# A change to a kernel

A Trainium2 kernel in raw Bass. Each change is traced through the code before it is run; then its result is given, and at the end why.

## The inputs

From the reference program:

~~~python
D_MODEL = 1024
BATCH = 1
SEQ = 256
DEPTH = 1
DEC_BATCH = 8
DEC_SEQ = 16
PAST_LEN = 128
CHUNK = 64
D_MIX = D_MODEL
D_RET = D_MIX // 2
D_CONV = D_MIX - D_RET
N_RET_HEADS = 4
HEAD_DIM = D_RET // N_RET_HEADS
CONV_W = 3
N_EXPERTS = 32
TOP_K = 4
D_FF = D_MODEL
SWIGLU_LIMIT = 7.0
SWIGLU_ALPHA = 1.702
ROPE_BASE = 10000.0
LN_EPS = 1e-5
GN_EPS = 1e-5
MOE_BLOCK = 128
DEEPNORM_ALPHA = (2.0 * DEPTH) ** 0.25
DEEPNORM_BETA = (8.0 * DEPTH) ** -0.25
D_IN_PROJ = 4 * D_RET + 3 * D_CONV
kernel_name = "hybrid_retention_shortconv_moe_step"
_drawn_inputs = setup_inputs
def setup_inputs(seed: int = 0) -> dict:
    key = jax.random.key(seed)
    ks = jax.random.split(key, 24)
    f32 = jnp.float32
    nrm = lambda k, shape, scale: jax.random.normal(k, shape, f32) * scale
    return {
        "x_prompt": nrm(ks[0], (BATCH, SEQ, D_MODEL), 1.0),
        "x_sample": nrm(ks[1], (DEC_BATCH, DEC_SEQ, D_MODEL), 1.0),
        "state_retention": nrm(ks[2], (DEPTH, DEC_BATCH, N_RET_HEADS, HEAD_DIM, HEAD_DIM), 0.3),
        "state_conv": nrm(ks[3], (DEPTH, DEC_BATCH, CONV_W - 1, D_CONV), 1.0),
        "w_in": nrm(ks[4], (DEPTH, D_MODEL, D_IN_PROJ), D_MODEL ** -0.5),
        "beta_ret": 1.0 + nrm(ks[5], (DEPTH, D_RET), 0.02),
        "beta_conv": 1.0 + nrm(ks[6], (DEPTH, D_CONV), 0.02),
        "conv_w": nrm(ks[7], (DEPTH, CONV_W, D_CONV), CONV_W ** -0.5),
        "conv_b": nrm(ks[8], (DEPTH, D_CONV), 0.02),
        "w_out": nrm(ks[9], (DEPTH, D_MIX, D_MODEL), D_MIX ** -0.5 * DEEPNORM_BETA),
        "ln1_g": 1.0 + nrm(ks[10], (DEPTH, D_MODEL), 0.02),
        "ln1_b": nrm(ks[11], (DEPTH, D_MODEL), 0.02),
        "w_router": nrm(ks[12], (DEPTH, D_MODEL, N_EXPERTS), D_MODEL ** -0.5),
        "b_router": nrm(ks[13], (DEPTH, N_EXPERTS), 0.01),
        "w_gu": nrm(ks[14], (DEPTH, N_EXPERTS, D_MODEL, 2 * D_FF), D_MODEL ** -0.5),
        "b_gu": nrm(ks[15], (DEPTH, N_EXPERTS, 2 * D_FF), 0.01),
        "w_down": nrm(ks[16], (DEPTH, N_EXPERTS, D_FF, D_MODEL), D_FF ** -0.5 * DEEPNORM_BETA),
        "b_down": nrm(ks[17], (DEPTH, N_EXPERTS, D_MODEL), 0.01),
        "ln2_g": 1.0 + nrm(ks[18], (DEPTH, D_MODEL), 0.02),
        "ln2_b": nrm(ks[19], (DEPTH, D_MODEL), 0.02),
    }
def setup_inputs(seed=0):
    import zlib
    import numpy as np
    out = dict(_drawn_inputs(seed))
    spreads = {}
    factors = {'beta_ret': 4.618,
     'beta_conv': 3.648,
     'conv_b': 3.727,
     'b_router': 3.477,
     'b_gu': 8.0,
     'b_down': 8.0,
     'ln2_g': 2.895,
     'ln2_b': 2.841}
    for name, (base, spread) in spreads.items():
        noise = np.random.default_rng([zlib.crc32(name.encode()), seed]).standard_normal(out[name].shape)
        drawn = base * np.exp(spread * noise) if base else spread * noise
        out[name] = __import__('jax').numpy.asarray(drawn.astype(out[name].dtype))
    for name, factor in factors.items():
        out[name] = (out[name] * factor).astype(out[name].dtype)
    return out
~~~

## The kernel

This version passes the check below. Parts that the changes do not touch are left out, as marked.

~~~python
import math
from contextlib import ExitStack
import numpy as np
import concourse.bass as bass
from concourse import mybir
F32 = mybir.dt.float32
BF16 = mybir.dt.bfloat16
F32R = mybir.dt.float32r
I32 = mybir.dt.int32
U32 = mybir.dt.uint32
ALU = mybir.AluOpType
ACT = mybir.ActivationFunctionType
# ... lines 13 to 15 left out
SEQ, STREAMS, STEP = 256, 8, 16
PAST = 128
T = SEQ + STREAMS * STEP
NT = T // 128
PT = SEQ // 128
DR = 512
H, HD = 4, 128
# ... lines 23 to 40 left out
IN_COLS = [0, DR, 2 * DR, 3 * DR, 4 * DR + DC, 4 * DR + 2 * DC, 4 * DR]
IN_PIECES = 2 * len(IN_COLS)
PARTS = 2
OUT_PIECES = 4
MIX_PIECES = IN_PIECES + OUT_PIECES
GU_PIECES, DN_PIECES = 8, 4
PAIR_PIECES = 2 * (GU_PIECES + DN_PIECES)
SIDE = tuple(range(WIDE, WIDE + 4))
FIRST_FILLS = PAIR_PIECES - len(SIDE)
OLD_ROOMS = WIDE - RING + 1
CW = SEQ + 2 + STREAMS * (STEP + 2)
ZW = CW - 2
C_ID, C_IOTA, C_TRI, C_BM, C_TRIR, C_EC, C_SEL, C_OV, C_THR, C_HALF = np.cumsum(
    [0, 128, 1 + SLOTS, 128, 8, 96, 1, 32, OV, MORE]).tolist()
C_W = C_HALF + OV // 4
M_COS, M_SIN, M_QD, M_KD = np.cumsum([0, NT * 64, NT * 64, H * STEP]).tolist()
M_W = M_KD + NT * H
def constants():
    c = np.zeros((128, C_W), np.float32)
    p = np.arange(128)
# ... lines 61 to 67 stand in the diff
    c[:, C_OV:C_OV + OV] = np.arange(OV)
    c[:, C_THR:C_THR + MORE] = SLOTS * np.arange(1, MORE + 1)
    c[:, C_HALF:] = 4 * np.arange(OV // 4)
    gamma = 1.0 - 2.0 ** (-5.0 - np.arange(H))
    lg = np.log(gamma)
    m = np.zeros((128, M_W), np.float32)
    pos = np.stack([p, 128 + p, PAST + p % STEP], 1).astype(np.float32)
    inv = (np.float32(10000.0) ** (-np.arange(0, HD, 2, dtype=np.float32) / np.float32(HD))).astype(np.float32)
    ang = (pos[:, :, None] * inv).astype(np.float32)
    m[:, M_COS:M_SIN] = np.cos(ang).reshape(128, -1)
    m[:, M_SIN:M_QD] = np.sin(ang).reshape(128, -1)
    m[:, M_QD:M_KD] = np.exp(lg[:, None] * (np.arange(STEP) + 1.0)).reshape(1, -1)
    scale = HD ** -0.5
    left = np.stack([255 - p, 127 - p, STEP - 1 - p % STEP], 1)
    m[:, M_KD:] = (np.exp(lg * left[:, :, None]) * scale).reshape(128, -1)
    d = np.zeros((128, H, 4, 128))
    diff = p[None, :] - p[:, None]
    same = (p[None, :] // STEP) == (p[:, None] // STEP)
    for h in range(H):
        near = np.where(diff >= 0, np.exp(lg[h] * np.maximum(diff, 0)), 0.0)
# ... lines 88 to 91 left out
    return c, m, (d * scale).reshape(128, H * 512).astype(np.float32), np.exp(lg * STEP)
def build(nc, x_tok, x_t, s_ret, conv_in, w_in, w_out, chan, beta_ret, ln1, ln2, w_router, b_router,
          w_gu, b_gu, w_down, b_down, consts, mconsts, dmask, y_out, retp_out, rets_out, conv_out):
    carry = constants()[3]
    es = ExitStack()
    with es:
        def sb(name, shape, dt=F32, ctx=es):
            return ctx.enter_context(nc.sbuf_tensor(name, shape, dt))
        def sem(name):
            return es.enter_context(nc.semaphore(name))
        with ExitStack() as early:
            w_parts = sb("w_parts", [128, PARTS, 2, PW // 2], F32R, early)
        ring = sb("ring", [128, RING, PW])
        with ExitStack() as early:
            x_lo = sb("x_lo", [128, KC, T], F32R, early)
        xy = sb("xy", [128, NT, D])
        hid = sb("hid", [128, NT, D])
        lnp = sb("lnp", [128, 2, D])
        cst = sb("cst", [128, C_W])
        biasp = sb("biasp", [3 * E, 3 * D], BF16)
        sel_all = sb("sel_all", [3 * E, NB])
        rank_all = sb("rank_all", [128, NT, NB])
        gate_all = sb("gate_all", [128, NT, NB])
        etab = sb("etab", [1, OV], I32)
        ntab = sb("ntab", [1, 2], I32)
        stat = sb("stat", [128, NT, 2, 6])
        mv = sb("mv", [128, NT, 2])
        veps = sb("veps", [128, NT])
        rstd = sb("rstd", [128, NT])
# ... lines 121 to 127 stand in the diff
        xt = sb("xt", [128, KC, T], ctx=mix)
        qkt = sb("qkt", [128, 2 * H, T], ctx=mix)
        qo = sb("qo", [128, NT, DR], ctx=mix)
        gg = sb("gg", [128, NT, DR], ctx=mix)
        vv = sb("vv", [128, NT, DR], ctx=mix)
        zu = sb("zu", [128, CT * (ZW + CW)], ctx=mix)
        st0 = sb("st0", [128, H, STREAMS * HD], ctx=mix)
        kk = sb("kk", [128, NT, DR], ctx=mix)
        tmp = sb("tmp", [128, 2, DR], ctx=mix)
        mcst = sb("mcst", [128, M_W], ctx=mix)
        z = zu[:, 0:CT * ZW].rearrange("p (c n) -> p c n", c=CT)
        u = zu[:, CT * ZW:].rearrange("p (c n) -> p c n", c=CT)
        bias32 = zu[0:3 * E, 0:3 * D]
        chn = sb("chn", [128, CT, 5], ctx=mix)
        btr = sb("btr", [128, H], ctx=mix)
        cin = sb("cin", [128, CT, STREAMS, 2], ctx=mix)
        ust = sb("ust", [128, CT, 2 + 2 * STREAMS], ctx=mix)
        gst = sb("gst", [128, NT, H, 6], ctx=mix)
        gmv = sb("gmv", [128, NT, H, 2], ctx=mix)
        gve = sb("gve", [128, NT, H], ctx=mix)
# ... lines 148 to 154 left out
        room = vv[:, :, :].rearrange("p a b -> p (a b)")
        cut = [0]
        def carve(words):
            cut[0] += words
            assert cut[0] <= NT * DR
# ... lines 160 to 170 left out
        qmask = hflat[:, H * 512:H * 512 + 1024]
        dm = lnp[:, :, :].rearrange("p a b -> p (a b)")
        qT, kT = qkt[:, 0:H, :], qkt[:, H:2 * H, :]
# ... lines 174 to 185 left out
        with ExitStack() as gap:
            over_q = sb("over_q", [128, PW], ctx=gap)
            sb("kept_free", [128, (KC + 2 * H) * T + 2 * NT * DR - (4 * D + 3 * T + SLOTS + 3 * 512) - PW], ctx=gap)
            sb("kept_router", [128, NT * DR], ctx=gap)
# ... lines 190 to 209 left out
        qm_ready, qm_used = sem("qm_ready"), sem("qm_used")
# ... lines 211 to 213 left out
        vm_ready, sts_mm, sts_out = sem("vm_ready"), sem("sts_mm"), sem("sts_out")
# ... lines 215 to 257 left out
        block = es.enter_context(nc.Block())
        @block.sync
        def _(sp):
# ... lines 261 to 277 left out
            def expert_piece(j, ea, eb, dst):
                if j < 2 * GU_PIECES:
                    e, k = (ea, eb)[j // GU_PIECES], (j % GU_PIECES) * 128
                    return sp.dma_start(dst.unsqueeze(1), w_gu[bass.ds(e, 1), k:k + 128, :]
# ... lines 282 to 297 left out
            for j in order:
                if j == SIDE[0]:
                    sp.wait_ge(o_t_out, H)
                elif j == RING:
                    sp.wait_ge(conv_ready, CT)
                elif j == RING + 1:
                    sp.wait_ge(rets_stored[0], 16)
                elif j == RING + 2:
                    sp.wait_ge(rets_stored[1], 16)
                    sp.wait_ge(rets_stored[2], 16)
                elif j == RING + 3:
                    sp.wait_ge(rets_stored[3], 16)
                    sp.wait_ge(retp_stored, 16)
                elif j == SIDE[2]:
# ... lines 312 to 318 left out
                elif g < RING:
                    sp.wait_ge(piece_used, MIX_PIECES - RING + g + 1)
                elif g >= WIDE:
# ... lines 322 to 335 left out
            for t in (1, 0, 2):
                for n in range(2):
# ... lines 338 to 341 left out
                    o = slice(n * 512, (n + 1) * 512)
# ... lines 343 to 346 left out
        def _(pe):
            def products(i, h, tiles, operands, bank_free=None):
                parts = w_parts[:, (2 * i + h) % PARTS, :, :].rearrange("p s (k n) -> p s k n", n=512)
                for n, (x, w) in enumerate(((x_hi, 0), (x_lo, 0), (x_hi, 1))):
# ... lines 351 to 354 left out
                    elif n == 1:
# ... lines 356 to 368 left out
            def proj(group, tiles, done, operands, bank_free=None):
                for i in (2 * group, 2 * group + 1):
                    for h in range(2):
                        for t, mm in products(i, h, tiles, operands, bank_free):
                            if t == tiles - 1:
                                mm.then_inc(piece_used if h else half_used, 1)
                            elif h and i % 2:
                                mm.then_inc(done, 1)
            def tok_proj(group, banks):
                proj(group, NT, tok_mm, lambda t, x, w: (bank[banks[t]][:, :], x[:, t * 128:(t + 1) * 128], w))
# ... lines 379 to 388 left out
            for h in range(2):
                for t, mm in products(1, h, NT, lambda t, x, w: (bank[t][:, :], x[:, t * 128:(t + 1) * 128], w)):
                    if t == NT - 1:
                        mm.then_inc(piece_used if h else half_used, 1)
                    elif h:
# ... lines 394 to 401 left out
            for n, (src, b) in enumerate(((qo, 0), (qo, 1), (qo, 2), (kk, 7), (kk, 6), (kk, 0))):
# ... lines 403 to 408 left out
            def banks_after_g(c):
                if c < NT:
                    pe.wait_ge(g_out, c + 1)
                else:
                    pe.wait_ge(qk_t_out, 5)
            chan_proj(4, banks_after_g)
            pe.wait_ge(qk_t_out, 6)
            for h, b in enumerate((0, 1, 2, 7)):
                pe.matmul(bank[b][:, 0:256], kT[:, h, 0:128], qT[:, h, 0:256], start=True, stop=True)
                pe.matmul(bank[b][:, 256:384], kT[:, h, 128:256], qT[:, h, 128:256], start=True, stop=True)
                pe.matmul(bank[b][:, 384:512], kT[:, h, 256:384], qT[:, h, 256:384], start=True, stop=True)\
                    .then_inc(score_mm, 1)
            pe.wait_ge(c_out, CT)
            chan_proj(5)
            pe.wait_ge(score_out, H)
            pe.wait_ge(st_in, 16 * H)
            for h in range(H):
                o = slice(h * 128, (h + 1) * 128)
                s = scores[:, h, :]
# ... lines 428 to 438 stand in the diff
                o = slice(h * 128, (h + 1) * 128)
                pe.matmul(bank[7][:, o], kk[:, 0, o], vv[:, 0, o], start=True, stop=False)
                mm = pe.matmul(bank[7][:, o], kk[:, 1, o], vv[:, 1, o], start=False, stop=True)
            mm.then_inc(stp_mm, 1)
            pe.wait_ge(u_out, CT)
            chan_proj(6)
            pe.wait_ge(o_ready_m, NT)
            pe.wait_ge(stp_out, 1)
            for h, b in enumerate((0, 1, 2, 7)):
                for t in range(NT):
# ... lines 449 to 462 stand in the diff
            tr_banks = (0, 1)
            def wout(t, n, between={}):
                for c in range(KC):
                    if (t, n) == (0, 0) and c < H:
                        pe.wait_ge(o_t_out, c + 1)
                    if (t, n, c) == (0, 0, H):
                        pe.wait_ge(conv_ready, CT)
                    if c in between:
                        between[c]()
                    w = room(mixer_room(IN_PIECES + c // 2)).rearrange("p (k n) -> p k n", n=D)
                    mm = pe.matmul(bank[mix_banks[t][n]][:, :], qkt[:, c, t * 128:(t + 1) * 128],
                                   w[:, c % 2, n * 512:(n + 1) * 512], start=(c == 0), stop=(c == KC - 1))
                    if (t, n) == (NT - 1, 1) and c % 2 == 1:
                        mm.then_inc(piece_used, 1)
                if (t, n) != (NT - 1, 1):
                    mm.then_inc(mix_mm, 1)
            def transpose_h(t):
                if t:
                    pe.wait_ge(h_t_out, 2 * t)
# ... lines 482 to 498 left out
            def ranks(t):
                for q in range(t):
                    pe.matmul(bank[2][:, t * E:(t + 1) * E], ones, msk[:, q, :], start=(q == 0), stop=False)
                mm = pe.matmul(bank[2][:, t * E:(t + 1) * E], cst[:, C_TRI:C_TRI + 128], msk[:, t, :],
                               start=(t == 0), stop=True)
                mm.then_inc(rank_mm, 1)
            def early_ranks():
                pe.wait_ge(mask_ready, 2)
                ranks(0)
                ranks(1)
            def gather_first(t, chunks):
                for c in chunks:
                    mm = pe.matmul(bank[6 + c // 4][:, (c % 4) * 128:(c % 4 + 1) * 128],
                                   hid[:, t, c * 128:(c + 1) * 128], onehot[:, t, :],
                                   start=(t == 0 and c % 4 == 0), stop=(t == NT - 1), skip_group_check=True)
                    if t == NT - 1 and c % 4 == 3:
                        mm.then_inc(gathered if c == KC - 1 else gathered_low, 1)
            def gate_up_bias(a):
                for n in range(2):
                    for hf in range(2):
                        pe.matmul(bank[2 * a + n][64 * hf:64 * hf + 64, :], sel[:, a, :],
                                  biasp[:, n * FF + hf * 512:n * FF + (hf + 1) * 512], start=True, stop=False)
            wout(0, 0)
            streams(0)
            wout(0, 1)
            streams(1)
            wout(1, 0)
            streams(2)
            wout(1, 1)
            streams(3)
# ... lines 529 to 535 stand in the diff
            pe.wait_ge(first_slots, 1)
            gather_first(0, range(KC))
            gather_first(1, range(5))
            transpose_h(2)
            gather_first(1, range(5, 7))
            logits(2)
            gather_first(1, range(7, KC))
            pe.wait_ge(sel_ready, 1)
            gate_up_bias(0)
            pe.wait_ge(mask_ready, 3)
            ranks(2)
            pe.wait_ge(first_slots, 2)
            gather_first(2, range(KC))
            def count():
                pe.wait_ge(counts_in, 1)
                pe.matmul(bank[4][0:3 * E, 0:1], msk3, ones[:, 0:1], start=True, stop=True).then_inc(cnt_mm, 1)
            def count_before():
                pe.wait_ge(more_ready, 1)
                pe.matmul(bank[4][0:3 * E, 1:2], cst[0:E, C_TRIR:C_TRIR + 96], ovt[0:E, 0:1], start=True, stop=True)
                pe.matmul(bank[4][0:1, 2:3], ovt[0:E, 0:1], ones[0:E, 0:1], start=True, stop=True)\
# ... lines 556 to 565 left out
            def overflow_tables():
# ... lines 567 to 570 left out
                for t in range(NT):
                    o = slice(t * OV, (t + 1) * OV)
# ... lines 573 to 575 left out
                pe.matmul(bank[7][0:1, NT * OV:(NT + 1) * OV], cst[0:E, C_EC:C_EC + 1], oh, start=True, stop=True)\
# ... lines 577 to 702 left out
        def _(act):
            for k in range(4):
                act.dma_start(x_landed[:, k, :], x_t[k * 128:(k + 1) * 128, :]).then_inc(first_in[k], 16)
            act.dma_start(cst[:, :], consts).then_inc(cst_in, 16)
            act.dma_start(mcst[:, :], mconsts).then_inc(mcst_in, 16)
# ... lines 708 to 710 left out
            def load_states(*heads):
                for h in heads:
                    act.dma_start(st0[:, h, :].rearrange("p (b e) -> p b e", b=STREAMS),
# ... lines 714 to 726 left out
            for k in range(KC):
                if k < 4:
                    act.wait_ge(first_in[k], 32)
                elif k == 4:
# ... lines 731 to 750 left out
            act.dma_start(br[:, :], b_router.rearrange("(a n) -> a n", a=1).to_broadcast([128, E]))\
                .then_inc(router_in, 16)
            high_parts(11, 12, 13)
            for t in range(NT):
                tok_done(act, 2, t)
                act.copy(vv[:, t, :], bank[t][:, :]).then_inc(v_out, 1)
# ... lines 757 to 760 left out
            for n, (dst, b) in enumerate(((qT, 0), (qT, 1), (qT, 2), (kT, 7), (kT, 6), (kT, 0))):
# ... lines 762 to 769 left out
                chan_done(act, 4, c)
                act.copy(z[:, c, 0:T], bank[3 + c][:, 0:T]).then_inc(c_out, 1)
            high_parts(*range(21, 26))
            act.wait_ge(score_out, H)
            for n in range(2):
                act.dma_start(lnp[:, n, :], ln1[n:n + 1, :].to_broadcast([128, D])).then_inc(ln1_in, 16)
            act.wait_ge(stp_mm, 1)
            act.wait_ge(qk_t_out, 6)
            act.copy(kk[:, 0, :], bank[7][:, :]).then_inc(stp_out, 1)
            act.wait_ge(stp_out, 1)
            act.dma_start(retp_out.rearrange("h d e -> d h e"), kk[:, 0, :].rearrange("p (h e) -> p h e", h=H))\
                .then_inc(retp_stored, 16)
            act.wait_ge(ust_out, 2)
            act.dma_start(conv_out, ust[:, :, :]).then_inc(conv_stored, 16)
            high_parts(26, 27)
            act.wait_ge(piece_used, IN_PIECES)
            act.dma_start(xy[:, :, :], x_tok.rearrange("(t p) n -> p t n", p=128)).then_inc(x_in, 16)
            act.wait_ge(chan_in, 48)
            for h, b in enumerate((0, 1, 2, 7)):
                act.wait_ge(o_t, h + 1)
# ... lines 790 to 796 stand in the diff
            store_states(1)
            for t in range(NT):
                if t == 0:
                    store_states(2)
                    store_states(3)
                for n in range(2 if t < NT - 1 else 1):
                    act.wait_ge(h_t, 2 * t + n + 1)
                    act.copy(xt[:, 4 * n:4 * n + 4, t * 128:(t + 1) * 128],
                             bank[n][:, :].rearrange("p (k n) -> p k n", k=4)).then_inc(h_t_out, 1)
                act.wait_ge(nm_ready, t + 1)
                act.activation(ex[:, t, :], lg[:, t, :], ACT.Exp, bias=nm1[:, t:t + 1]).then_inc(exp_ready, 1)
            act.wait_ge(gathered_low, 1)
            act.copy(xg[:, 0:4, :].rearrange("p k n -> p (k n)"), bank[6][:, :]).then_inc(xg_ready, 1)
            def copy_gates(n):
                act.wait_ge(gt_mm, n)
                act.copy(gt[:, :], bank[5][:, 0:T]).then_inc(gt_ready, 1)
            def pair(p, first=False, last=False):
                if first:
                    copy_gates(1)
                for a in range(2):
# ... lines 817 to 824 left out
                for a in range(2):
                    act.wait_ge(piece_used, PAIR_PIECES * p + MIX_PIECES + 2 * GU_PIECES + DN_PIECES * (a + 1))
                    if first and a == 0:
                        for n in range(2):
                            act.dma_start(lnp[:, n, :], ln2[n:n + 1, :].to_broadcast([128, D])).then_inc(ln2_in, 16)
# ... lines 830 to 846 left out
                act.activation(xy[:, 0, n * 512:(n + 1) * 512], bank[last_banks[n]][:, :], ACT.Identity,
                               scale=rstd[:, 0:1], bias=shift[:, 0:1]).then_inc(y_scaled, 1)
        @block.gpsimd
        def _(pool):
            pool.memset(minus_half[:, :], -0.5).then_inc(pool_ready, 1)
            pool.wait_ge(pool_ready, 1)
            def low_parts(*halves):
                for n in halves:
                    i, h = n // 2, n % 2
                    pool.wait_ge(w_hi_ready, n - 1)
                    w = room(mixer_room(i))[:, h * (PW // 2):(h + 1) * (PW // 2)]
                    pool.tensor_tensor(w_parts[:, n % PARTS, 1, :], w, w_parts[:, n % PARTS, 0, :].bitcast(F32),
                                       ALU.subtract).then_inc(w_lo_ready, 1)
            low_parts(*range(2, 8))
            pool.wait_ge(x_lo_ready, KC)
            pool.wait_ge(piece_used, 1)
            pool.memset(qmask, 0.0).then_inc(pool_ready, 1)
            low_parts(*range(8, 26))
            for t in range(NT):
                pool.wait_ge(gn_var, t + 1)
# ... lines 867 to 879 stand in the diff
                pool.tensor_tensor(rstd[:, n:n + 1], veps[:, n:n + 1], minus_half[:, 0:1], ALU.pow)\
                    .then_inc(ln_rstd, 1)
# ... lines 882 to 893 stand in the diff
            for n in range(2):
                pool.wait_ge(y_scaled, n + 1)
                o = slice(n * 512, (n + 1) * 512)
                pool.tensor_tensor(xy[:, 0, o], xy[:, 0, o], lnp[:, 0, o], ALU.mult).then_inc(y_gained, 1)
                row_rstd(NT + 1 + n)
                pool.wait_ge(y_gained, n + 1)
                pool.tensor_tensor(xy[:, 0, o], xy[:, 0, o], lnp[:, 1, o], ALU.add).then_inc(y_pool, 1)
        @block.vector
        def _(dve):
            chain = [0]
            def link(ins):
                chain[0] += 1
                ins.then_inc(dve_step, 1)
                dve.wait_ge(dve_step, chain[0])
            for k in range(KC):
                dve.wait_ge(x_hi_ready, k + 1)
                dve.tensor_tensor(x_lo[:, k, :], x_landed[:, k, :], x_hi[:, k, :].bitcast(F32), ALU.subtract)\
                    .then_inc(x_lo_ready, 1)
            dve.wait_ge(mcst_in, 16)
            for n, (dst, b) in enumerate(((qo, 0), (qo, 1), (qo, 2), (kk, 3), (kk, 4), (kk, 5))):
                t = n % NT
                cos = mcst[:, M_COS + 64 * t:M_COS + 64 * t + 64].unsqueeze(1)
                sin = mcst[:, M_SIN + 64 * t:M_SIN + 64 * t + 64].unsqueeze(1)
                src = bank[b][:, :].rearrange("p (h s d) -> p h s d", s=2, d=64)
                out = dst[:, t, :].rearrange("p (h s d) -> p h s d", s=2, d=64)
                pc = tmp[:, 0, :].rearrange("p (h s d) -> p h s d", s=2, d=64)
                ps = tmp[:, 1, :].rearrange("p (h s d) -> p h s d", s=2, d=64)
                tok_done(dve, n // NT, t)
                dve.tensor_tensor(tmp[:, 0, :].rearrange("p (a d) -> p a d", d=64),
                                  bank[b][:, :].rearrange("p (a d) -> p a d", d=64),
                                  cos.to_broadcast([128, 8, 64]), ALU.mult)
                for s in range(2):
                    ins = dve.tensor_tensor(ps[:, :, s, :], src[:, :, 1 - s, :], sin.to_broadcast([128, H, 64]), ALU.mult)
                link(ins)
                dve.tensor_tensor(out[:, :, 0, :], pc[:, :, 0, :], ps[:, :, 0, :], ALU.subtract)
                ins = dve.tensor_tensor(out[:, :, 1, :], pc[:, :, 1, :], ps[:, :, 1, :], ALU.add)
                ins.then_inc(rotated, 1)
                dve.wait_ge(rotated, n + 1)
            for t in range(NT):
                dve.wait_ge(g_sig, t + 1)
                dve.tensor_tensor(gg[:, t, :], gg[:, t, :], bank[3 + t][:, :], ALU.mult).then_inc(g_out, 1)
            dve.wait_ge(bias_in, 96)
            link(dve.tensor_copy(biasp[:, :], bias32))
            for n in (1, 2):
                for m in range(n, 3):
                    r = slice(E * m, E * (m + 1))
                    ins = dve.tensor_tensor(bias32[r, :], bias32[r, :], biasp[r, :], ALU.subtract)
                    link(ins)
                    ins = dve.tensor_copy(biasp[r, :], bias32[r, :])
                    if n < m:
                        link(ins)
            ins.then_inc(bias_split, 1)
            dve.wait_ge(dm_in, 16)
            dve.wait_ge(pool_ready, 2)
            for h, b in enumerate((0, 1, 2, 7)):
                dve.wait_ge(score_mm, h + 1)
# ... lines 950 to 964 stand in the diff
            dve.memset(u[:, :, 0:2], 0.0)
            dve.tensor_copy(sview[:, :, :, 0:2], cin[:, :, :, :])
            for c in range(CT):
                chan_done(dve, 5, c)
                b = bank[3 + c]
                dve.tensor_tensor(u[:, c, 2:SEQ + 2], b[:, 0:SEQ], z[:, c, 0:SEQ], ALU.mult)
# ... lines 971 to 978 stand in the diff
                .then_inc(ust_out, 1)
            dve.wait_ge(qk_t_out, 6)
            for t in range(NT):
                ins = dve.tensor_tensor(kk[:, t, :].rearrange("p (h d) -> p h d", h=H),
                                        kk[:, t, :].rearrange("p (h d) -> p h d", h=H),
                                        mcst[:, M_KD + t * H:M_KD + (t + 1) * H].unsqueeze(2)
                                        .to_broadcast([128, H, HD]), ALU.mult)
            ins.then_inc(kd_ready, 1)
            dve.wait_ge(qm_used, H)
            for t in range(NT):
                for h in range(H):
                    ins = dve.bn_stats(gst[:, t, h, :], bank[t][:, h * 128:(h + 1) * 128])
                link(ins)
                for h in range(H):
                    ins = dve.bn_aggr(gmv[:, t, h, :], gst[:, t, h, :])
                link(ins)
                dve.tensor_scalar_add(gve[:, t, :], gmv[:, t, :, 1], EPS).then_inc(gn_var, 1)
            for t in range(NT):
                dve.wait_ge(gn_rstd, t + 1)
                for h in range(H):
                    ins = dve.tensor_scalar(qo[:, t, h * 128:(h + 1) * 128], bank[t][:, h * 128:(h + 1) * 128],
                                            gmv[:, t, h, 0:1], grs[:, t, h:h + 1], ALU.subtract, ALU.mult)
                ins.then_inc(o_free, 1)
                dve.wait_ge(o_free, t + 1)
                dve.tensor_tensor(qo[:, t, :], qo[:, t, :], gg[:, t, :], ALU.mult).then_inc(o_ready_m, 1)
            for c in range(CT):
                ins = dve.tensor_scalar(z[:, c, :], u[:, c, 0:ZW], chn[:, c, 0:1], chn[:, c, 3:4], ALU.mult, ALU.add)
            for tap in (1, 2):
                link(ins)
                for c in range(CT):
                    ins = dve.scalar_tensor_tensor(z[:, c, :], u[:, c, tap:tap + ZW], chn[:, c, tap:tap + 1],
                                             z[:, c, :], ALU.mult, ALU.add)
            link(ins)
            for c in range(CT):
                chan_done(dve, 6, c)
                b = bank[3 + c]
                dve.scalar_tensor_tensor(qkt[:, H + c, 0:SEQ], b[:, 0:SEQ], chn[:, c, 4:5], z[:, c, 0:SEQ],
                                         ALU.mult, ALU.mult)
                zs = z[:, c, SEQ + 2:SEQ + 2 + (STREAMS - 1) * (STEP + 2) + STEP]
                zs = bass.AP(tensor=zs.tensor, offset=zs.offset,
                             ap=[list(zs.ap[0]), [STEP + 2, STREAMS], [1, STEP]])
                dve.scalar_tensor_tensor(qkt[:, H + c, SEQ:T].rearrange("p (b i) -> p b i", b=STREAMS),
                                         b[:, SEQ:T].rearrange("p (b i) -> p b i", b=STREAMS), chn[:, c, 4:5],
# ... lines 1022 to 1033 stand in the diff
            mix_banks = ((0, 1), (2, 7), (3, 4))
            def residual(t, n):
                b, o = bank[mix_banks[t][n]], slice(n * 512, (n + 1) * 512)
                if (t, n) != (NT - 1, 1):
                    dve.wait_ge(mix_mm, 2 * t + n + 1)
                else:
                    dve.wait_ge(piece_used, MIX_PIECES)
                link(dve.scalar_tensor_tensor(b[:, :], xy[:, t, o], ALPHA, b[:, :], ALU.mult, ALU.add))
                ins = dve.bn_stats(stat[:, t, n, :], b[:, :])
                if n == 1:
                    link(ins)
            def first_norm(t):
                for n in range(2):
                    b, o = bank[mix_banks[t][n]], slice(n * 512, (n + 1) * 512)
                    ins = dve.scalar_tensor_tensor(b[:, :], b[:, :], mv[:, t, 0:1], lnp[:, 0, o],
                                                   ALU.subtract, ALU.mult)
                    if n == 1:
                        link(ins)
                dve.wait_ge(ln_rstd, t + 1)
                for n in range(2):
                    b, o = bank[mix_banks[t][n]], slice(n * 512, (n + 1) * 512)
                    dve.scalar_tensor_tensor(hid[:, t, o], b[:, :], rstd[:, t:t + 1], lnp[:, 1, o],
                                             ALU.mult, ALU.add).then_inc(h_ready, 1)
            iota = cst[:, C_IOTA:C_IOTA + E]
            def choose(t):
                dve.wait_ge(logit_mm, t + 1)
                dve.tensor_tensor(lg[:, t, :], bank[5][:, t * E:(t + 1) * E], br[:, :], ALU.add).then_inc(lg_out, 1)
                dve.wait_ge(lg_out, t + 1)
                link(dve.max(m8[:, t, :], lg[:, t, :]))
                dve.tensor_scalar(nm1[:, t:t + 1], m8[:, t, 0:1], -1.0, None, ALU.mult).then_inc(nm_ready, 1)
# ... lines 1064 to 1069 left out
            def softmax(t):
                dve.wait_ge(exp_ready, t + 1)
                link(dve.tensor_tensor(ex[:, t, :], ex[:, t, :], msk[:, t, :], ALU.mult))
                link(dve.reduce_sum(gs[:, t, 0:1], ex[:, t, :], AXX))
                link(dve.reciprocal(gs[:, t, 1:2], gs[:, t, 0:1]))
                dve.tensor_scalar(gate_all[:, t, 0:E], ex[:, t, :], gs[:, t, 1:2], None, ALU.mult)\
                    .then_inc(gates_out, 1)
            def first_pair_slots(t0, t1):
                dve.wait_ge(rank_mm, t1)
                n = t1 - t0
                link(dve.scalar_tensor_tensor(rank_all[:, t0:t1, 0:E], bank[2][:, t0 * E:t1 * E]
                                              .rearrange("p (t e) -> p t e", t=n), 1.0, msk[:, t0:t1, :],
                                              ALU.add, ALU.mult))
                dve.tensor_tensor(onehot[:, t0:t1, :].rearrange("p t (a s) -> p t a s", a=2),
                                  cst[:, C_IOTA + 1:C_IOTA + 1 + SLOTS].unsqueeze(1).unsqueeze(1)
                                  .to_broadcast([128, n, 2, SLOTS]),
                                  rank_all[:, t0:t1, 0:2].unsqueeze(3).to_broadcast([128, n, 2, SLOTS]),
                                  ALU.is_equal).then_inc(first_slots, 1)
            def rows_of(n):
                dve.tensor_copy(sel[:, :, :], sel_all[:, bass.ds(2 * n, 2)].unsqueeze(2)
                                .to_broadcast([3 * E, 2, SLOTS])).then_inc(sel_ready, 1)
            dve.wait_ge(x_in, 16)
            dve.wait_ge(ln1_in, 32)
            dve.wait_ge(router_in, 32)
            residual(0, 0)
            new_states(0)
            residual(0, 1)
            row_stats(0, 1)
            new_states(1)
            first_norm(0)
            residual(1, 0)
            new_states(2)
            residual(1, 1)
            row_stats(1, 2)
            new_states(3)
            link(dve.memset(ones, 1.0))
            first_norm(1)
            choose(0)
            residual(2, 0)
            choose(1)
            dve.wait_ge(conv_ready, CT)
            first_pair_slots(0, 2)
            residual(2, 1)
            row_stats(2, 3)
            first_norm(2)
            dve.wait_ge(h_t, 2 * NT)
            dve.tensor_copy(xt[:, 4:8, 256:384], bank[1][:, :].rearrange("p (k n) -> p k n", k=4)).then_inc(h_t_out_v, 1)
            link(dve.tensor_copy(sel_all[:, 0:E], cst[0:3 * E, C_SEL:C_SEL + E]))
            rows_of(0)
            choose(2)
            first_pair_slots(2, 3)
            dve.wait_ge(gathered, 1)
            dve.tensor_copy(xg[:, 4:8, :].rearrange("p k n -> p (k n)"), bank[7][:, :]).then_inc(xg_ready_v, 1)
            for t in range(NT):
                softmax(t)
            m3 = msk3.rearrange("p (r e) -> p r e", r=3)
            link(dve.tensor_tensor(msk3[:, 0:E], msk[:, 0, :], msk[:, 1, :], ALU.add))
            link(dve.tensor_tensor(msk3[:, 0:E], msk3[:, 0:E], msk[:, 2, :], ALU.add))
            dve.tensor_copy(m3[:, 1:3, :], m3[:, 0:1, :].to_broadcast([128, 2, E])).then_inc(counts_in, 1)
# ... lines 1129 to 1131 left out
            rows = slice(0, 3 * E)
            def more_blocks():
                dve.wait_ge(cnt_mm, 1)
                link(dve.tensor_copy(cnt, bank[4][rows, 0:1]))
                link(dve.tensor_scalar(thr_w, cst[rows, C_THR:C_THR + MORE], cnt, None, ALU.is_lt))
                dve.reduce_sum(more, thr_w, AXX).then_inc(more_ready, 1)
            def overflow_blocks():
# ... lines 1139 to 1141 left out
                link(dve.tensor_tensor(end, cum, more, ALU.add))
                orow = cst[rows, C_OV:C_OV + OV]
                dve.tensor_scalar(ws, orow, cum, None, ALU.is_ge)
                link(dve.tensor_scalar(wq, orow, end, None, ALU.is_lt))
                link(dve.tensor_tensor(oh, ws, wq, ALU.mult))
                link(dve.tensor_scalar(ws, orow, cum, -float(SLOTS), ALU.subtract, ALU.mult))
                link(dve.scalar_tensor_tensor(off, ws, -float(SLOTS), oh, ALU.add, ALU.mult))
                dve.tensor_copy(sel_all[:, E:E + OV], oh).then_inc(ov_ready, 1)
                link(dve.tensor_scalar(half[:, 2:], cst[0:1, C_HALF:C_W], half[:, 0:1], None, ALU.is_lt))
                link(dve.reduce_sum(half[:, 1:2], half[:, 2:], AXX))
                dve.tensor_scalar(ntab[:, 0:1], half[:, 1:2], float(E // 4 - 1), None, ALU.add)
# ... lines 1153 to 1159 left out
            def gated_slots(n):
                og4 = onehot_g[:, :, :].rearrange("p t (a s) -> p t a s", a=2)
                gate = gate_all[:, :, bass.ds(2 * n, 2)].unsqueeze(3).to_broadcast([128, NT, 2, SLOTS])
                dve.tensor_tensor(og4, onehot[:, :, :].rearrange("p t (a s) -> p t a s", a=2), gate, ALU.mult)\
                    .then_inc(onehot_ready, 1)
            def slots_of(n):
                iota4 = cst[:, C_IOTA + 1:C_IOTA + 1 + SLOTS].unsqueeze(1).unsqueeze(1).to_broadcast([128, NT, 2, SLOTS])
                rank = rank_all[:, :, bass.ds(2 * n, 2)].unsqueeze(3).to_broadcast([128, NT, 2, SLOTS])
# ... lines 1168 to 1171 left out
            def pair(p, first=False, last=False):
# ... lines 1173 to 1176 left out
                for a in range(2):
# ... lines 1178 to 1184 left out
                    dve.scalar_tensor_tensor(up_c[:, :], up_c[:, :], 1.0, gate_c[:, :], ALU.add, ALU.mult)\
# ... lines 1186 to 1188 left out
                    dve.tensor_tensor(act_h[:, a, :], up_c[:, :], sig[:, :], ALU.mult).then_inc(act_ready, 1)
# ... lines 1190 to 1202 left out
                for i in range(2 * NT):
                    t, hf = i // 2, i % 2
                    o = slice(hf * 512, (hf + 1) * 512)
# ... lines 1206 to 1208 left out
                    if first:
                        dve.scalar_tensor_tensor(xy[:, t, o], hid[:, t, o], ALPHA, bank[2 + i % 3][:, :],
                                                 ALU.mult, ALU.add).then_inc(y_added, 1)
                    else:
                        dve.tensor_tensor(xy[:, t, o], xy[:, t, o], bank[2 + i % 3][:, :], ALU.add)\
# ... lines 1214 to 1227 left out
            def shift_0():
                dve.wait_ge(ln_rstd, NT + 1)
                dve.scalar_tensor_tensor(shift[:, 0:1], mv[:, 0, 0:1], -1.0, rstd[:, 0:1], ALU.mult, ALU.mult)\
                    .then_inc(y_shift, 1)
            def centre(t):
                for n in range(2):
                    b = bank[last_banks[2 * t + n]]
                    dve.scalar_tensor_tensor(b[:, :], b[:, :], mv[:, t, 0:1], lnp[:, 0, n * 512:(n + 1) * 512],
                                             ALU.subtract, ALU.mult).then_inc(y_centred, 1)
            def finish(t):
                dve.wait_ge(ln_rstd, NT + t + 1)
                for n in range(2):
                    o = slice(n * 512, (n + 1) * 512)
                    dve.wait_ge(y_centred, 2 * (t - 1) + n + 1)
                    dve.scalar_tensor_tensor(xy[:, t, o], bank[last_banks[2 * t + n]][:, :], rstd[:, t:t + 1],
                                             lnp[:, 1, o], ALU.mult, ALU.add).then_inc(y_done, 1)
# ... lines 1244 to 1251 left out
def kernel(x_prompt, x_sample, state_retention, state_conv, w_in, beta_ret, beta_conv, conv_w, conv_b, w_out,
# ... lines 1253 to 1256 left out
    x = np.concatenate([np.asarray(x_prompt).reshape(SEQ, D), np.asarray(x_sample).reshape(STREAMS * STEP, D)])
# ... lines 1258 to 1260 left out
    arrays = {
        "x_tok": a(x), "x_t": a(x.T), "s_ret": a(np.asarray(state_retention)[0]),
        "conv_in": a(np.asarray(state_conv)[0].reshape(STREAMS, 2, CT, 128).transpose(3, 2, 0, 1)),
# ... lines 1264 to 1272 left out
    outs = {"y": (T, D), "retp": (H, HD, HD), "rets": (STREAMS, H, HD, HD), "convs": (128, CT, 2 + 2 * STREAMS)}
# ... lines 1274 to 1278 left out
    y, conv = r["y"], r["convs"].transpose(2, 1, 0).reshape(2 + 2 * STREAMS, DC)
    return (y[:SEQ].reshape(1, SEQ, D), y[SEQ:].reshape(STREAMS, STEP, D),
            r["retp"].reshape(1, 1, H, HD, HD), a(conv[:2]).reshape(1, 1, 2, DC),
            r["rets"].reshape(1, STREAMS, H, HD, HD), a(conv[2:]).reshape(1, STREAMS, 2, DC))
~~~

## The check

Each version is built for the chip and then run in the instruction-level simulator with its race detector on. The run must end, and the outputs must be finite and agree with the reference within bounds. A version can fail by a data race, a semaphore race, a deadlock, NaN or inf, wrong values, a read of memory that it has not written, or a refusal by the build. The simulator fills memory that was never written with NaN and refuses most reads of bytes that still belong to an earlier tile.

## Change 1, to the kernel above

~~~diff
--- before.py
+++ after.py
@@ -61,7 +61,7 @@
     c[:, C_ID:C_ID + 128] = np.eye(128)
     c[:, C_IOTA:C_IOTA + 1 + SLOTS] = np.arange(1 + SLOTS)
     c[:, C_TRI:C_TRI + 128] = p[:, None] < p[None, :]
-    c[:, C_BM:C_BM + 8] = (p[:, None] // STEP) == np.arange(8)
+    c[:, C_BM:C_BM + 2] = (p[:, None] // STEP) % 2 == np.arange(2)
     c[:, C_TRIR:C_TRIR + 96] = p[:, None] < (np.arange(96) % E)[None, :]
     c[:, C_EC] = p
     c[:, C_SEL:C_SEL + E] = (p[:, None] % E) == np.arange(E)
@@ -121,7 +121,8 @@
         shift = sb("shift", [128, NT])
         minus_half = sb("minus_half", [128, 16])
         ident = cst[:, C_ID:C_ID + 128]
-        bank = [es.enter_context(nc.psum_tensor(f"bank{i}", [128, 512], F32)) for i in range(8)]
+        banks = es.enter_context(nc.psum_tensor("bank", [128, 8, 512], F32))
+        bank = [banks[:, i, :] for i in range(8)]
         mix = ExitStack()
         with ExitStack() as early:
             x_hi = sb("x_hi", [128, KC, T], F32R, early)
@@ -428,11 +429,14 @@
                 mm = pe.matmul(bank[0][:, o], s[:, 0:128], vv[:, 0, o], start=True, stop=True)
                 pe.matmul(bank[1][:, o], s[:, 128:256], vv[:, 0, o], start=True, stop=False)
                 pe.matmul(bank[1][:, o], s[:, 256:384], vv[:, 1, o], start=False, stop=True)
-                pe.matmul(bank[2][:, o], s[:, 384:512], vv[:, 2, o], start=True, stop=False)
+                pe.matmul(bank[2][:, o], s[:, 384:512], vv[:, 2, o], start=True, stop=False, skip_group_check=True)
                 pe.wait_ge(qm_ready, h + 1)
-                for b in range(STREAMS):
-                    mm = pe.matmul(bank[2][:, o], qmask[:, b * 128:(b + 1) * 128],
-                                   st0[:, h, b * HD:(b + 1) * HD], start=False, stop=(b == STREAMS - 1))
+                for r in range(2):
+                    for j in range(4):
+                        b = 2 * j + r
+                        mm = pe.matmul(bank[2][32 * j:32 * j + 32, o], qmask[:, (8 * h + b) * 32:(8 * h + b + 1) * 32],
+                                       st0[:, h, b * HD:(b + 1) * HD], start=False, stop=(r == 1),
+                                       skip_group_check=True)
                 mm.then_inc(qm_used, 1)
             pe.wait_ge(kd_ready, 1)
             for h in range(H):
@@ -449,14 +453,15 @@
                     mm = pe.transpose(bank[b][:, t * 128:(t + 1) * 128], qo[:, t, h * 128:(h + 1) * 128], ident)
                 mm.then_inc(o_t, 1)
             def streams(h):
-                for n in range(2):
-                    i = 2 * h + n
-                    pe.wait_ge(vm_ready, i + 1)
-                    if i >= 2:
-                        pe.wait_ge(sts_out, i - 1)
-                    mm = pe.matmul(bank[5 + i % 2][:, :], kk[:, 2, h * 128:(h + 1) * 128],
-                                   tmp[:, i % 2, :], start=True, stop=True)
-                    mm.then_inc(sts_mm, 1)
+                if h == 0:
+                    pe.wait_ge(vm_ready, 2)
+                elif h >= 2:
+                    pe.wait_ge(sts_out, h - 1)
+                for q in range(4):
+                    r = slice(32 * q, 32 * q + 32)
+                    mm = pe.matmul(bank[3 + q][:, (h % 2) * 256:(h % 2 + 1) * 256], kk[r, 2, h * 128:(h + 1) * 128],
+                                   tmp[r, :, h * 128:(h + 1) * 128], start=True, stop=True, skip_group_check=True)
+                mm.then_inc(sts_mm, 1)
             for i in range(OUT_PIECES):
                 mixer_wait(pe, IN_PIECES + i)
             mix_banks = ((0, 1), (2, 7), (3, 4))
@@ -529,7 +534,7 @@
             pe.wait_ge(router_in, 32)
             transpose_h(0)
             wout(2, 0)
-            pe.wait_ge(sts_out, 2 * H)
+            pe.wait_ge(sts_out, H)
             logits(0)
             transpose_h(1)
             wout(2, 1, {2: lambda: logits(1), 6: early_ranks})
@@ -790,7 +795,7 @@
                 act.activation(qkt[:, h, :], bank[b][:, 0:T], ACT.Copy, scale=btr[:, h:h + 1])\
                     .then_inc(o_t_out, 1)
             def store_states(h):
-                act.wait_ge(sts_out, 2 * h + 2)
+                act.wait_ge(sts_out, h + 1)
                 act.dma_start(rets_out[:, h].rearrange("b d e -> d b e"),
                               st0[:, h, :].rearrange("p (b e) -> p b e", b=STREAMS)).then_inc(rets_stored[h], 16)
             store_states(0)
@@ -867,13 +872,8 @@
                 pool.tensor_tensor(grs[:, t, :], gve[:, t, :], minus_half[:, 0:H], ALU.pow).then_inc(gn_rstd, 1)
             low_parts(26, 27)
             def v_streams(i):
-                if i >= 2:
-                    pool.wait_ge(sts_mm, i - 1)
-                h, b0 = i // 2, (i % 2) * 4
-                pool.tensor_tensor(tmp[:, i % 2, :].rearrange("p (b e) -> p b e", b=4),
-                                   vv[:, 2, h * 128:(h + 1) * 128].unsqueeze(1).to_broadcast([128, 4, HD]),
-                                   cst[:, C_BM + b0:C_BM + b0 + 4].unsqueeze(2).to_broadcast([128, 4, HD]), ALU.mult)\
-                    .then_inc(vm_ready, 1)
+                pool.tensor_tensor(tmp[:, i, :], vv[:, 2, :], cst[:, C_BM + i:C_BM + i + 1].to_broadcast([128, DR]),
+                                   ALU.mult).then_inc(vm_ready, 1)
             def row_rstd(t):
                 pool.wait_ge(ln_var, t + 1)
                 n = t % NT
@@ -882,12 +882,9 @@
             pool.wait_ge(cst_in, 16)
             pool.wait_ge(v_out, NT)
             pool.wait_ge(rotated, 2 * NT)
-            for i in range(4):
+            for i in range(2):
                 v_streams(i)
-            row_rstd(0)
-            for i in range(4, 2 * H):
-                v_streams(i)
-            for t in range(1, NT):
+            for t in range(NT):
                 row_rstd(t)
             row_rstd(NT)
             pool.wait_ge(ln2_in, 32)
@@ -950,15 +947,14 @@
                 dve.tensor_tensor(scores[:, h, :], bank[b][:, :], dm[:, h * 512:(h + 1) * 512], ALU.mult)\
                     .then_inc(score_out, 1)
             def q_slabs(h):
-                if h:
-                    dve.wait_ge(qm_used, h)
-                flat = qmask.rearrange("p (b c) -> p b c", b=STREAMS)
+                flat = qmask[:, h * 256:(h + 1) * 256]
                 for_b = bass.AP(tensor=flat.tensor, offset=flat.offset,
-                                ap=[list(flat.ap[0]), [128 + STEP, STREAMS], [1, STEP]])
-                dve.tensor_tensor(for_b, qT[:, h, SEQ:].rearrange("p (b i) -> p b i", b=STREAMS),
-                                  mcst[:, M_QD + h * STEP:M_QD + (h + 1) * STEP].unsqueeze(1)
-                                  .to_broadcast([128, STREAMS, STEP]), ALU.mult).then_inc(qm_ready, 1)
-            q_slabs(0)
+                                ap=[list(flat.ap[0]), [64, STREAMS // 2], [32 + STEP, 2], [1, STEP]])
+                dve.tensor_tensor(for_b, qT[:, h, SEQ:].rearrange("p (j r i) -> p j r i", r=2, i=STEP),
+                                  mcst[:, M_QD + h * STEP:M_QD + (h + 1) * STEP].unsqueeze(1).unsqueeze(1)
+                                  .to_broadcast([128, STREAMS // 2, 2, STEP]), ALU.mult).then_inc(qm_ready, 1)
+            for h in range(H):
+                q_slabs(h)
             dve.wait_ge(chan_in, 48)
             dve.wait_ge(bias_split, 1)
             sview = u[:, :, SEQ + 2:].rearrange("p c (b i) -> p c b i", b=STREAMS)
@@ -971,8 +967,6 @@
                 dve.tensor_tensor(sview[:, c, :, 2:], b[:, SEQ:T].rearrange("p (b i) -> p b i", b=STREAMS),
                                   z[:, c, SEQ:T].rearrange("p (b i) -> p b i", b=STREAMS), ALU.mult)\
                     .then_inc(u_out, 1)
-            for h in range(1, H):
-                q_slabs(h)
             dve.wait_ge(u_out, CT)
             dve.tensor_copy(ust[:, :, 0:2], u[:, :, SEQ:SEQ + 2]).then_inc(ust_out, 1)
             dve.tensor_copy(ust[:, :, 2:].rearrange("p c (b r) -> p c b r", r=2), sview[:, :, :, STEP:])\
@@ -1022,12 +1016,10 @@
                                          zs, ALU.mult, ALU.mult).then_inc(conv_ready, 1)
             dve.wait_ge(st_in, 16 * H)
             def new_states(h):
-                for n in range(2):
-                    i = 2 * h + n
-                    dve.wait_ge(sts_mm, i + 1)
-                    o = slice(n * 512, (n + 1) * 512)
-                    dve.scalar_tensor_tensor(st0[:, h, o], st0[:, h, o], float(carry[h]), bank[5 + i % 2][:, :],
-                                             ALU.mult, ALU.add).then_inc(sts_out, 1)
+                dve.wait_ge(sts_mm, h + 1)
+                own = st0[:, h, :].rearrange("p (q n) -> p q n", q=4)
+                dve.scalar_tensor_tensor(own, own, float(carry[h]), banks[:, 3:7, (h % 2) * 256:(h % 2 + 1) * 256],
+                                         ALU.mult, ALU.add).then_inc(sts_out, 1)
             def row_stats(t, count):
                 link(dve.bn_aggr(mv[:, t, :], stat[:, t, :, :].rearrange("p a b -> p (a b)")))
                 dve.tensor_scalar_add(veps[:, t:t + 1], mv[:, t, 1:2], EPS).then_inc(ln_var, 1)
~~~

### Trace

1. The hunks in order.
   - `constants`: `C_BM` gets two parity columns instead of eight stream columns.
   - PSUM: one tensor `banks` [128, 8, 512]; `bank[i]` becomes a view of it.
   - PE scores: stream products go to 32-partition slices of bank 2, from 32-column slabs of `qmask`.
   - `streams(h)`: four K=32 matmuls into banks 3 to 6, half `h % 2`; `vm_ready`, `sts_out` and `sts_mm` are recounted.
   - PE wait before `logits(0)`: `sts_out` 2H becomes H.
   - `store_states`: `sts_out` becomes h+1.
   - Pool: `v_streams(i)` fills `tmp[:, i, :]`, i = 0, 1; the `sts_mm` wait goes; `row_rstd` calls are regrouped.
   - DVE: `q_slabs` gets a new layout, and all four heads run early without the `qm_used` wait.
   - DVE `new_states(h)`: one instruction reads `banks[:, 3:7, ...]`.

2. Constants and `tmp`. `(p // STEP) % 2 == np.arange(2)` marks even and odd streams. `v_streams(0)` and `v_streams(1)` multiply `vv[:, 2, :]`, 512 wide, by a [128, 1] column broadcast to [128, 512]. All operands are SBUF, so Pool may take them. `pool.wait_ge(cst_in, 16)`, `v_out` NT and `rotated` 2·NT precede, so the inputs are present and the rotation's use of `tmp` is over. Each half is written once, so the removed `sts_mm` wait protected a reuse that no longer occurs. PE takes `vm_ready` 2 before its first read. This closes.

3. Slab layout. For head h, `flat` starts at 256h and the pattern writes 64j + 48r + i. Slab b = 2j + r starts at 32b = 64j + 32r, so the value is at slab column 16r + i. For h=0, b=0 that is 0..15; for h=1, b=3 (j=1, r=1) the writes start at 256+112 = 368, and the slab starts at (8+3)·32 = 352, column 16. For h=3, b=7 the slab starts at 992 and ends at 1024, the width of `qmask`. The output row is 32j + 16r + i = 16b + i, the right token. The other half of each slab is zero from `pool.memset(qmask, 0.0)`, for which `dve.wait_ge(pool_ready, 2)` waits.

   Dropping `qm_used` is sound since heads now occupy separate 256-column ranges. `qm_ready` still reaches h+1 in order. The layout closes.

4. Does accumulation in bank 2 survive quadrant outputs? `start=True` on `bank[2][:, o]` covers all 128 partitions and sets bits for columns o in all four quadrants. The Trainium skill (PSUM) says a matmul without `first_mm` adds where the bit is set, so r=0 and r=1 both add. Head 1's start clears bits over the bank but leaves head 0's finished data. These products have K=128, hence one row tile, and column tiles 0, 32, 64, 96. Values close.

5. State product. For q, `kk[r, 2, ...]` and `tmp[r, :, h*128...]` both start at partition 32q, K=32, M=128, N=2·128=256. Output column r·128+e of bank 3+q is stream 2q+r. In `st0`, `own[:, q, n]` is column 256q+n = (2q+r)·128+e. The mapping agrees. Row start 96 with 32 partitions is one of the tile positions the Trainium skill (TensorE) lists, and each row tile has its own bank, so the row-tile hazard between two TensorE writes is avoided. DVE's single instruction has one PSUM tensor input and one SBUF input, both [128, 4, 256], which is within the one-PSUM-input rule.

6. Who else uses banks 3 to 6 before `streams(0)`? `chan_proj(6)` leaves its result in `bank[3 + c]`, read by DVE before each `conv_ready`. `wout(0, 0)` runs `pe.wait_ge(conv_ready, CT)` before `streams(0)`. Entry to the banks closes.

7. Between heads: `streams(1)` has no wait at all, since h == 1 matches neither branch. It writes columns 256:512 of banks 3 to 6, while `new_states(0)`, released by `sts_mm` 1, reads columns 0:256 of the same four banks. Are the bytes disjoint? Yes. Is the bank use ordered? No: `sts_mm` orders only streams(0) before new_states(0). `streams(2)` waits `sts_out` 1, so head 0's half is free, but `new_states(1)` may still be reading the other half; `streams(3)` waits `sts_out` 2 with `new_states(2)` in the same position. The replaced code alternated banks 5 and 6 and waited for the previous reader of that bank. The Trainium skill (PSUM) says a TensorE write and a VectorE read in one bank × quadrant collide even at disjoint columns. This is an unordered bank conflict that can happen.

8. Exit from the banks. `mix_banks = ((0, 1), (2, 7), (3, 4))`, so `wout(2, 0)` writes all 512 columns of bank 3. The PE order is `streams(3)`, `pe.wait_ge(router_in, 32)`, `transpose_h(0)`, `wout(2, 0)`, and only then `pe.wait_ge(sts_out, H)`. Inside `wout(2, 0)` the waits on `o_t_out` and `conv_ready` apply only to (0, 0), and `between` is empty.

   Which state reads are known finished? `streams(3)` guarantees `sts_out` 2, heads 0 and 1. Heads 2 and 3 also lie in banks 3 to 6: head 2 in columns 0:256, head 3 in 256:512. On DVE the order is `first_norm(0)`, `residual(1, 0)`, `new_states(2)`, `residual(1, 1)`, `row_stats(1, 2)`, `new_states(3)`.

9. Could `transpose_h(0)` supply the order? Part of its body is left out. It transposes `hid` tile 0, whose `h_ready` increments come from `first_norm(0)`, before `new_states(2)`. The printed wait is only `if t: pe.wait_ge(h_t_out, 2 * t)`, skipped for t=0. To reach past `new_states(3)` it would need a count from `first_norm(1)`, which tile 0 does not need. `router_in` counts input DMAs only.

   So after `first_norm(0)` PE does tile 0's transposes and then opens bank 3 with `start=True`, while DVE still has residuals and two state updates to go. `wout(2, 0)` writes bytes that `new_states(2)` and `new_states(3)` read. Previously banks 5 and 6 held the states, and `logits(0)` in bank 5 was the first reuse, hence the wait's place. The wait did not move with the banks. This is a same-byte race and would also corrupt states. `wout(2, 1)`, into bank 4, comes after the wait and closes.

10. Remaining places. `store_states(h)` waits `sts_out` h+1, matching one increment per head, with no other incrementer. `row_rstd(0)` now follows two `v_streams` calls that wait on nothing from LN, so no cycle appears. Bank views slice like the other views, such as `qT`, that the kernel slices.

11. Weighing. Layout, values and counts agree. Two PSUM faults stand. The unordered same-bank access between `streams(h+1)` and `new_states(h)` can be met first in program order. The stronger is `wout(2, 0)` overwriting bank 3 before the reads by `new_states(2)` and `new_states(3)`, with no printed wait between them. Wrong state outputs would follow from it, but the race comes first. The forecast is a data race in PSUM.

Verdict before the run: it fails with a data race (chance of passing: 4 in 100).

### Result

The version failed with a data race.

~~~text
PsumBankConflict: PSUM bank conflict (core 0): DVE READ(bank) and the earlier PE WRITE(bank) both use PSUM bank 3, partitions 0-31, and nothing orders them: the earlier instruction is PE instruction #677 and engine DVE is only synchronized with PE instructions through #668.
Prior Instruction I-1845 :  PE Matmult out=[dt.float32@bank_set+1792:[[4096, 128], [1, 256]]] in=[dt.float32@tmp_set+128:[[1024, 32], [512, 2], [1, 128]], dt.float32@kk_set+1152:[[1536, 32], [1, 128]]] start_tensor_calc=True stop_tensor_calc=True tile_size=(32, 128) tile_position=(0, 0) 
Current Instruction I-3490 : DVE TensorScalarPtr wait:S[sts_mm]>=1 out=[dt.float32@st0_set:[[4096, 128], [1, 1024]]] in=[dt.float32@st0_set:[[4096, 128], [1, 1024]], 0.6017103034320723, dt.float32@bank_set+1536:[[4096, 128], [512, 4], [1, 256]]] op0=AluOpType.mult reverse0=False op1=AluOpType.add reverse1=False apply_transpose=False is_tensor_scalar_addr=False is_scalar_tensor_tensor=True is_tensor_tensor_scan=False negate_second_output=False  update:S[sts_out]++1
~~~

## Trying a fix

Steps 7 to 9 found this. PE #677, at `bank_set+1792`, is `streams(1)` writing bank 3 from column 256; DVE's `sts_mm` >= 1 covers PE only through #668, while `new_states(0)` reads from +1536. Both missing orders need mending: between heads, and before `wout(2, 0)` reopens bank 3.

~~~diff
--- before.py
+++ after.py
@@ -456,6 +456,6 @@
                 if h == 0:
                     pe.wait_ge(vm_ready, 2)
-                elif h >= 2:
-                    pe.wait_ge(sts_out, h - 1)
+                else:
+                    pe.wait_ge(sts_out, h)
                 for q in range(4):
                     r = slice(32 * q, 32 * q + 32)
@@ -534,6 +534,6 @@
             pe.wait_ge(router_in, 32)
             transpose_h(0)
+            pe.wait_ge(sts_out, H)
             wout(2, 0)
-            pe.wait_ge(sts_out, H)
             logits(0)
             transpose_h(1)
~~~

Each `streams(h)` now follows `new_states(h - 1)`, and `wout(2, 0)` follows all four state reads. No cycle appears: `new_states(h)` needs only `streams(h)` and residuals whose products PE issues earlier, and `new_states(3)` precedes `choose(0)`, the first DVE step needing later PE work. Counts reach exactly H. The risk left is a second fault hidden by the first, in the slab accumulation or in reuse behind left-out lines; it weighs little. Chance of passing: 87 in 100.

The patched version passed the check.

The message bears out step 7 alone, not "Steps 7 to 9": steps 8 and 9 concern another fault. The pass confirms the two waits together; neither hunk was run alone, and the patched version was not run on a chip. The patch cures the fault, giving up the overlap of each `streams` with the previous `new_states`, and of `wout(2, 0)` with the last state reads. The forecast's "needs only" is false: `first_norm(0)`, ahead of `new_states(2)`, waits `ln_rstd` from Pool. Still no cycle arises, since `row_rstd(0)` waits on nothing from later PE work.

## Why change 1 failed

The rule that decides the case is the Trainium skill's (PSUM): a TensorE write and a VectorE read in one bank × quadrant collide even at disjoint columns. In the old kernel the two halves of each head alternated between banks 5 and 6 (`bank[5 + i % 2]`, i = 2h + n), and PE waited `sts_out` for that bank's previous reader. On a chip an actual overlap raises `PSUM_COLLISION` and mostly corrupts the read; not run.

The trace in hindsight. Step 7 decided it: it names the missing wait at h == 1, the shared banks and `new_states(0)`. Step 11 calls the `wout(2, 0)` overwrite of bank 3 the stronger fault, but the message names step 7's, which step 11 also placed first in program order. The fault of steps 8 and 9 was not reported and not run in isolation; step 9 rests partly on the left-out body of `transpose_h`. The patched version does not have it, since the wait for `sts_out` H now precedes `wout(2, 0)`.

To carry over. When a change packs two alternating PSUM buffers into halves of the same banks, check that each TensorE write is ordered after the last access by another engine to any column of that bank in the quadrants it writes, and move each old reuse wait ahead of the first new user of the banks.
